# A change to a kernel

A Trainium2 kernel in Tile. Each change is traced through the code before it is run; then its result is given, and at the end why.

## The inputs

From the reference program:

~~~python
D_MODEL = 1024
BATCH = 1
SEQ = 2048
DEPTH = 1
GRID_W = 64
CTX_LEN = 256
D_MIX = D_MODEL
EPS = 1e-6
A_GROUPS = 4
A_WIDTH = D_MIX // 2
A_GROUP_DIM = A_WIDTH // A_GROUPS
CHUNK_A = 128
ROWS_PER_CHUNK = CHUNK_A // GRID_W
B_HEADS = 4
B_WIDTH = D_MIX - A_WIDTH
B_DV = B_WIDTH // B_HEADS
B_DK = B_DV // 2
B_KEY_WIDTH = B_HEADS * B_DK
GATE_RANK = 16
GATE_TAU = 16.0
CHUNK_B = 64
N_GROUPS = 8
EXPERTS_PER_GROUP = 8
N_EXPERTS = N_GROUPS * EXPERTS_PER_GROUP
TOP_K = 2
D_EXPERT = D_MODEL // 2
MOE_BLOCK = 128
OFF_AU = 0
OFF_AV = OFF_AU + A_WIDTH
OFF_BQ = OFF_AV + A_WIDTH
OFF_BR = OFF_BQ + B_KEY_WIDTH
OFF_BK = OFF_BR + B_WIDTH
OFF_BV = OFF_BK + B_KEY_WIDTH
OFF_BG = OFF_BV + B_WIDTH
D_IN = OFF_BG + 2 * GATE_RANK
kernel_name = 'hymba_gmlp_gla_hmoe_dit'
_drawn_inputs = setup_inputs
def setup_inputs(seed: int = 0) -> dict:
    key = jax.random.key(seed)
    ks = jax.random.split(key, 32)
    L, D = DEPTH, D_MODEL
    nrm = lambda k, shape, s: jax.random.normal(k, shape, jnp.float32) * s
    return {
        'x': nrm(ks[0], (BATCH, SEQ, D), 1.0),
        'c': nrm(ks[1], (BATCH, D), 1.0),
        'ctx': nrm(ks[2], (BATCH, CTX_LEN, D), 1.0),
        'c_ctx': nrm(ks[3], (D,), 1.0),
        'w_mod': nrm(ks[4], (L, D, 6 * D), 0.5 * D ** -0.5),
        'b_mod': nrm(ks[5], (L, 6 * D), 0.01),
        'g_norm1': 1.0 + nrm(ks[6], (L, D), 0.01),
        'w_in': nrm(ks[7], (L, D, D_IN), D ** -0.5),
        'ln_v_g': 1.0 + nrm(ks[8], (L, A_WIDTH), 0.01),
        'ln_v_b': nrm(ks[9], (L, A_WIDTH), 0.01),
        'w_sp': nrm(ks[10], (L, A_GROUPS, CHUNK_A, CHUNK_A), CHUNK_A ** -0.5),
        'b_sp': 1.0 + nrm(ks[11], (L, A_GROUPS, CHUNK_A), 0.01),
        'w_gate_up': nrm(ks[12], (L, 2, GATE_RANK, B_KEY_WIDTH), GATE_RANK ** -0.5),
        'b_gate': nrm(ks[13], (L, 2, B_KEY_WIDTH), 0.01),
        'g_gla': 1.0 + nrm(ks[14], (L, B_WIDTH), 0.01),
        'w_out': nrm(ks[15], (L, D_MIX, D), D_MIX ** -0.5),
        'g_norm2': 1.0 + nrm(ks[16], (L, D), 0.01),
        'w_router_g': nrm(ks[17], (L, D, N_GROUPS), D ** -0.5),
        'b_router_g': nrm(ks[18], (L, N_GROUPS), 0.01),
        'w_router_e': nrm(ks[19], (L, D, N_EXPERTS), D ** -0.5),
        'b_router_e': nrm(ks[20], (L, N_EXPERTS), 0.01),
        'w1': nrm(ks[21], (L, N_EXPERTS, D, D_EXPERT), D ** -0.5),
        'w3': nrm(ks[22], (L, N_EXPERTS, D, D_EXPERT), D ** -0.5),
        'w2': nrm(ks[23], (L, N_EXPERTS, D_EXPERT, D), D_EXPERT ** -0.5),
        'g_final': 1.0 + nrm(ks[24], (D,), 0.01),
    }
def setup_inputs(seed=0):
    import zlib
    import numpy as np
    out = dict(_drawn_inputs(seed))
    spreads = {}
    factors = {'ctx': 6.405,
     'c_ctx': 8.0,
     'b_mod': 4.192,
     'g_norm1': 8.0,
     'ln_v_g': 8.0,
     'ln_v_b': 8.0,
     'b_sp': 8.0,
     'b_gate': 8.0,
     'g_gla': 8.0,
     'g_norm2': 8.0,
     'b_router_g': 8.0,
     'b_router_e': 25.258,
     'g_final': 31.505}
    for name, (base, spread) in spreads.items():
        noise = np.random.default_rng([zlib.crc32(name.encode()), seed]).standard_normal(out[name].shape)
        drawn = base * np.exp(spread * noise) if base else spread * noise
        out[name] = __import__('jax').numpy.asarray(drawn.astype(out[name].dtype))
    for name, factor in factors.items():
        out[name] = (out[name] * factor).astype(out[name].dtype)
    return out
~~~

## The kernel

This version passes the check below. Parts that the changes do not touch are left out, as marked.

~~~python
from contextlib import ExitStack
import concourse.bass as bass
import concourse.tile as tile
from concourse import mybir
from concourse._compat import with_exitstack
F32 = mybir.dt.float32
F32R = mybir.dt.float32r
BF = mybir.dt.bfloat16
I32 = mybir.dt.int32
U32 = mybir.dt.uint32
AF = mybir.ActivationFunctionType
OP = mybir.AluOpType
AX = mybir.AxisListType
P = 128
S, D, LC = 2048, 1024, 256
KD = D // P
NT, NCT = S // P, LC // P
NP, NCP = NT // 2, NCT // 2
H, DK, DV, CB = 4, 64, 128, 64
G, NE, EG, F = 8, 64, 8, 512
KF = F // P
EPS = 1e-6
RS_C = 2.0 ** -65.56
@with_exitstack
def kernel_body(ctx: ExitStack, tc: tile.TileContext, a: dict, out: bass.AP):
# ... lines 26 to 28 left out
    const = ctx.enter_context(tc.tile_pool(name="const", bufs=1))
    dram = ctx.enter_context(tc.tile_pool(name="dram", bufs=1, space=bass.MemoryType.DRAM))
    ps1 = ExitStack()
    psp = ps1.enter_context(tc.tile_pool(name="ps", bufs=1, space=bass.MemoryType.PSUM))
    wa = ctx.enter_context(tc.tile_pool(name="wa", bufs=14))
    wb = ctx.enter_context(tc.tile_pool(name="wb", bufs=16))
    p1s = ExitStack()
    p1k = p1s.enter_context(tc.tile_pool(name="p1k", bufs=1))
    p1x = p1s.enter_context(tc.tile_pool(name="p1x", bufs=4))
    NB = {"tp": 2, "mm": 4, "aux": 2}
    def pt(tag, shape, name):
        return psp.tile(list(shape), F32, name=name, tag=tag, bufs=NB[tag])
    def dt(name, shape):
        return dram.tile(list(shape), F32, name=name)
# ... lines 43 to 51 left out
    def rsqrt(sm, dst, src, scale, n):
        x = sm.tile([P, n], F32, name="rs_x", tag=f"rs_x{n}", bufs=2)
        t = sm.tile([P, n], F32, name="rs_t", tag=f"rs_t{n}", bufs=2)
        vec.tensor_scalar(x, src, scale, EPS, op0=OP.mult, op1=OP.add)
        vec.tensor_scalar(t.bitcast(I32), x.bitcast(I32), 1, 0x7FFFFFFF,
                          op0=OP.logical_shift_right, op1=OP.bitwise_xor)
        vec.tensor_scalar(dst, t, RS_C, None, op0=OP.mult)
        for _ in range(3):
            vec.scalar_tensor_tensor(t, dst, -0.5, dst, op0=OP.mult, op1=OP.mult)
            vec.tensor_tensor(t, t, x, op=OP.mult)
            vec.scalar_tensor_tensor(dst, t, 1.5, dst, op0=OP.add, op1=OP.mult)
    def split_w(raw, hi, lo):
        act.activation(hi, raw, AF.Copy)
        vec.tensor_tensor(lo, raw, hi.bitcast(F32), op=OP.subtract)
    def mm3(o, lh, ll, wh, wl, start, stop):
        pe.matmul(o, lh, wh, start=start, stop=False)
        pe.matmul(o, lh, wl, start=False, stop=False)
        pe.matmul(o, ll, wh, start=False, stop=stop)
    def wraw(stg, src, n, per, cols, tag="x", bufs=2):
        out_ = []
        for k0 in range(0, n, per):
            m = min(per, n - k0)
            raw = stg.tile([P, m, cols], F32, name="raw", tag=tag, bufs=bufs)
            sp.dma_start(out=raw, in_=src[:, k0:k0 + m])
            out_.append(raw)
        return out_
    def wsplit1(raw, wp, hs, ls):
        m, cols = raw.shape[1], raw.shape[2]
        hi = wp.tile([P, m, cols], F32R, name="hi", tag="w")
        lo = wp.tile([P, m, cols], F32R, name="lo", tag="w")
        split_w(raw, hi, lo)
        hs += [hi[:, i] for i in range(m)]
        ls += [lo[:, i] for i in range(m)]
    def cload(name, shape, src=None, dt=F32, p=const):
        t = p.tile(list(shape), dt, name=name)
        sp.dma_start(out=t, in_=a[name] if src is None else src)
        return t
    es = ExitStack()
    wk = es.enter_context(tc.tile_pool(name="p1a", bufs=1))
    XT = {}
    def xload(pr):
        isc = pr < 0
        XT[pr] = []
        for t in range(2):
            x = wk.tile([P, D], F32, name="x", tag="x", bufs=2)
            r0 = (2 * (pr + NCP if isc else pr) + t) * P
            sp.dma_start(out=x, in_=(a["ctx"] if isc else a["x"])[r0:r0 + P])
            XT[pr].append(x)
    cs = cload("cs", [P, KD, 2])
# ... lines 101 to 103 left out
    sig = const.tile([P, KD, 2], F32, name="sig")
    act.activation(sig, cs, AF.Silu)
    aT = const.tile([P, KD, 2], F32, name="aT")
    shT = const.tile([P, KD, 2], F32, name="shT")
    mrow = wa.tile([2, 2, 512], F32, name="mrow0", tag="w"), wa.tile([2, 2, 512], F32, name="mrow1", tag="w")
    bmod = wa.tile([2, D], F32, name="bmod0", tag="w"), wa.tile([2, D], F32, name="bmod1", tag="w")
# ... lines 110 to 112 left out
    mtile = [wb.tile([P, D], F32, name="wt", tag="w") for _ in range(2 * KD)]
# ... lines 114 to 118 left out
    wup = p1k.tile([33, H, 2, DK], F32, name="wup")
# ... lines 120 to 125 left out
    dec = p1k.tile([P, 2 * (NT + NCT), H], F32, name="dec")
# ... lines 127 to 129 left out
    zgT = [wk.tile([33, P], F32, name=f"zgT{i}") for i in range(2)]
    for z in zgT:
        vec.memset(z[32:33], 1.0)
    sf = [wk.tile([64, 512], F32, name=f"sf{i}") for i in range(2)]
    vec.memset(sf[0], 0.0)
    tt = wk.tile([P, 4, P], F32, name="tt")
    wsp = wk.tile([P, 4, P], F32, name="wsp")
    lng = wk.tile([P, 4], F32, name="lng")
    nsf = 0
    def xnorm(pr):
        ss = wk.tile([P, 2], F32, name="ss", tag="ss")
        for t in range(2):
            sq = wk.tile([P, D], BF, name="sq", tag="ke")
            act.activation(sq, XT[pr][t], AF.Square, accum_out=ss[:, t:t + 1])
        rs = wk.tile([P, 2], F32, name="rs", tag="rs")
        rsqrt(wk, rs, ss, 1.0 / D, 2)
        for t in range(2):
            vec.tensor_scalar(XT[pr][t], XT[pr][t], rs[:, t:t + 1], None, op0=OP.mult)
    XH, XL = {}, {}
    def xhl_new(pr, g):
        for X, n in ((XH, "xh"), (XL, "xl")):
            if g == 0:
                X[pr] = []
            X[pr].append(p1x.tile([P, 2, 256], F32R, name=n, tag=n))
        return XH[pr][-1], XL[pr][-1]
    def xtr(pr, g):
        isc = pr < 0
# ... lines 157 to 162 left out
        xf = wk.tile([P, 2, 256], F32, name="xf", tag="xf", bufs=2)
        j = 1 if isc else 0
        for i in range(2):
            c = 2 * g + i
# ... lines 167 to 169 left out
        if not isc:
            pool.dma_start(out=xD[pr, :, 2 * g:2 * g + 2], in_=xf)
    KG, PV, KZ, VV, LA, PB, PR, KDt, KE = ({} for _ in range(9))
    def lhs(pr, t, k):
        ts = slice(t * P, (t + 1) * P)
        return XH[pr][k // 2][:, k % 2, ts], XL[pr][k // 2][:, k % 2, ts]
    def kv_mm(pr, t, k0, k1):
        ti = 2 * pr + t
# ... lines 178 to 184 left out
        if k1 == KD:
            KZ[ti] = wk.tile([P, 288], F32, name="kz", tag="kz", bufs=2)
            act.activation(KZ[ti], KG[ti], AF.Copy)
            VV[ti] = wk.tile([P, 512], F32, name="vv", tag="vv", bufs=2)
# ... lines 189 to 191 left out
    def zg_t(ti):
        pz = pt("tp", [32, P], "pz")
        pe.transpose(pz, KZ[ti][:, 256:288], ident)
        vec.tensor_copy(zgT[ti % 2][0:32], pz)
    def lg_mm(ti):
        lg = pt("aux", [P, 512], "lg")
        pe.matmul(lg, zgT[ti % 2], wup_f, start=True, stop=True)
        LA[ti] = wk.tile([P, 512], F32, name="la", tag="la")
        e1 = wk.tile([P, 512], F32, name="e1", tag="e1")
        act.activation(e1, lg, AF.Abs)
        act.activation(e1, e1, AF.Exp, scale=-1.0)
        act.activation(e1, e1, AF.Ln, bias=1.0)
        vec.scalar_tensor_tensor(LA[ti], lg, 0.0, e1, op0=OP.min, op1=OP.subtract)
    def pb_mm(ti):
        isc = ti < 0
        ci = 2 * (ti + NCT)
        la = LA[ti]
        lav = la.rearrange("p (h d k) -> p d h k", h=H, d=2)
        pr_ = pt("aux", [P, 2, H, DK], "pr_")
        pe.matmul(pr_[:, 0], str_f, lav[:, 0], start=True, stop=True)
        pe.matmul(pr_[:, 1], str_b, lav[:, 1], start=True, stop=True)
        if not isc:
            pb = pt("aux", [P, 2, H, DK], "pb")
            pe.matmul(pb[:, 0], tri_f, lav[:, 0], start=True, stop=True)
            pe.matmul(pb[:, 1], tri_b, lav[:, 1], start=True, stop=True)
        pd = pt("tp", [P, H, 2], "pd")
        for h in range(H):
            pe.matmul(pd[:, h], la[:, h * P:(h + 1) * P], chm, start=True, stop=True)
        kk = KZ[ti][:, 0:256].rearrange("p (h k) -> p h k", h=H)
        er = wk.tile([P, 2, H, DK], F32, name="er", tag="er")
        act.activation(er, pr_, AF.Exp)
        KDt[ti] = wk.tile([P, H, 2, DK], F32, name="kd", tag="kd")
        for d in range(2):
            vec.tensor_tensor(KDt[ti][:, :, d], kk, er[:, d], op=OP.mult)
        if not isc:
            en = wk.tile([P, 2, H, DK], F32, name="en", tag="e1")
            act.activation(en, pb, AF.Exp, scale=-1.0)
            KE[ti] = wk.tile([P, H, 2, DK], F32, name="ke", tag="ke")
            for d in range(2):
                vec.tensor_tensor(KE[ti][:, :, d], kk, en[:, d], op=OP.mult)
            eb = wk.tile([P, 512], F32, name="eb", tag="eb")
# ... lines 233 to 235 left out
    def pk_tr(ti):
        pk = pt("aux", [P, 512], "pk")
        for h in range(H):
            pe.transpose(pk[:, h * P:(h + 1) * P], KE[ti][:, h].rearrange("p d k -> p (d k)"), ident)
        kt = wk.tile([P, 512], F32, name="kt", tag="kt")
        vec.tensor_copy(kt, pk)
        pool.dma_start(out=kveD[ti, :, 0:512], in_=kt)
    def pkv_mm(ti):
        nonlocal nsf
        ci = 2 * (ti + NCT)
        for c in range(2):
            cc = slice(64 * c, 64 * c + 64)
            pkv = pt("aux", [P, 512], "pkv")
            for h in range(H):
                hs = slice(h * P, (h + 1) * P)
                pe.matmul(pkv[:, hs], KDt[ti][cc, h].rearrange("p d k -> p (d k)"), VV[ti][cc, hs],
                          start=True, stop=True)
            s0, s1 = sf[nsf % 2], sf[(nsf + 1) % 2]
            nsf += 1
            if ti >= 0:
                pool.dma_start(out=sD[2 * ti + c], in_=s0)
            kb = wk.tile([P, 512], F32, name="kb", tag="kb", bufs=2)
# ... lines 258 to 263 left out
    PU, PAV, GU, GA = {}, {}, {}, {}
    def u_mm(pr, cp, i):
        if i == 0:
            PU[pr, cp] = pt("mm", [P, 2, 256], "pu")
        cs_ = slice((2 * cp + i) * P, (2 * cp + i + 1) * P)
        for k in range(KD):
            mm3(PU[pr, cp][:, i], uh[k][:, cs_], ul[k][:, cs_], XH[pr][k // 2][:, k % 2], XL[pr][k // 2][:, k % 2],
                k == 0, k == KD - 1)
    def u_gelu(pr, cp):
        GU[cp] = wk.tile([P, 2, 256], F32, name="gu", tag="gu", bufs=2)
        act.activation(GU[cp], PU[pr, cp], AF.Gelu_apprx_tanh)
    def av_mm(pr, t, k0, k1):
        if k0 == 0:
            PAV[t] = pt("mm", [P, 512], "pav")
        for k in range(k0, k1):
            lh, ll = lhs(pr, t, k)
            mm3(PAV[t], lh, ll, ah[k], al[k], k == 0, k == KD - 1)
    def av_ln(t):
        ga = GA[t] = wk.tile([P, 4, P], F32, name="ga", tag="ga", bufs=2)
        act.activation(ga, PAV[t], AF.Gelu_apprx_tanh)
        st = wk.tile([P, 4, 6], F32, name="st", tag="st")
        mv = wk.tile([P, 4, 2], F32, name="mv", tag="mv")
# ... lines 286 to 289 left out
        rs = wk.tile([P, 4], F32, name="rs4", tag="rs4")
# ... lines 291 to 293 left out
    def psx_mm(pr, t):
        ti, ga = 2 * pr + t, GA[t]
        ts = slice(t * P, (t + 1) * P)
        psx = pt("aux", [P, 4, P], "psx")
        for g in range(4):
            pe.matmul(psx[:, g], ga[:, g], wsp[:, g], start=True, stop=True)
        mf = wk.tile([P, 4, P], F32, name="mf", tag="mf")
        for g in range(4):
            vec.scalar_tensor_tensor(mf[:, g], psx[:, g], lng[:, g:g + 1], tt[:, g], op0=OP.mult, op1=OP.add)
        for cp in range(2):
            vec.tensor_tensor(mf[:, 2 * cp:2 * cp + 2], mf[:, 2 * cp:2 * cp + 2], GU[cp][:, :, ts], op=OP.mult)
        pool.dma_start(out=mxD[ti, :, 0:4], in_=mf)
# ... lines 306 to 320 left out
    vec.scalar_tensor_tensor(aT, pmt[:, KD:], 1.0, g1T[:, :, None].to_broadcast([P, KD, 2]), op0=OP.add, op1=OP.mult)
    kgs = [lambda i=i: wsplit1(raw_kg[i], wa, kgh, kgl) for i in range(3)]
    vs = [lambda i=i: wsplit1(raw_v[i], wa, vh, vl) for i in range(4)]
    for f in (kgs[0], vs[0], vs[1], kgs[1], vs[2], kgs[2], vs[3]):
        f()
# ... lines 326 to 329 left out
    def ua_load(i):
        src, k = (a["w_u"], i) if i < KD else (a["w_av"], i - KD)
        raw = wk.tile([P, 512], F32, name="raw", tag="gu" if i % 4 < 2 else "ga", bufs=2)
        sp.dma_start(out=raw, in_=src[:, k])
        raw_ua.append(raw)
    def ua_split(i):
        hs, ls = (uh, ul) if i < 4 else (ah, al)
        hi = wb.tile([P, 2, 512], F32R, name="hi", tag="w")
        lo = wb.tile([P, 2, 512], F32R, name="lo", tag="w")
        for j in range(2):
            split_w(raw_ua[2 * i + j], hi[:, j], lo[:, j])
            hs.append(hi[:, j])
            ls.append(lo[:, j])
    lnb = wk.tile([P, 512], F32, name="lnb", tag="eb")
    bsp = wk.tile([1, 512], F32, name="bsp", tag="mf")
# ... lines 345 to 366 left out
    for g in range(4):
        pe.matmul(ptt[:, g], lnb[:, g * P:(g + 1) * P], wsp[:, g], start=True, stop=False)
        pe.matmul(ptt[:, g], ones[0:1], bsp[:, g * P:(g + 1) * P], start=False, stop=True)
    vec.tensor_copy(tt, ptt)
    ua_split(3)
# ... lines 372 to 378 left out
    for pr in range(NP):
# ... lines 380 to 382 left out
        if pr:
            psx_mm(pr - 1, 0)
        else:
            pkv_mm(-1)
        kv_mm(pr, 1, 0, 2)
# ... lines 388 to 394 left out
        if nx:
            xnorm(pr + 1)
        else:
            raw_q = wraw(wk, a["w_q"], KD, 4, 256)
            raw_r = wraw(wk, a["w_r"], KD, 2, 512)
# ... lines 400 to 425 left out
    T = NT - 1
# ... lines 427 to 437 left out
    QP, RP = {}, {}
    def q_mm(ti):
        QP[ti] = pt("mm", [P, 256], "pq")
        for k in range(KD):
            mm3(QP[ti], *lhs(ti // 2, ti % 2, k), qh[k], ql[k], k == 0, k == KD - 1)
    def r_mm(ti, k0, k1):
        if k0 == 0:
            RP[ti] = pt("mm", [P, 512], "prr")
        for k in range(k0, k1):
            mm3(RP[ti], *lhs(ti // 2, ti % 2, k), rh[k], rl[k], k == 0, k == KD - 1)
# ... lines 448 to 453 left out
    for e in range(NE):
        if e + 1 < NE:
            seq += [(e + 1, k) for k in range(KD)]
        seq += [(e, KD + k) for k in range(KF)]
    W, WT = {}, []
    NW, NR = 27, 28
    def wload(n):
        for m in range(len(W), min(n, len(seq))):
            if m < NR:
                WT.append((wa if m < 14 else wb if m < NW else wk).tile([P, D], F32, name=f"we{m}", tag="w" if m < NW else f"we{m}"))
            e, k = seq[m]
            W[e, k] = WT[m % NR]
            sp.dma_start(out=W[e, k], in_=a["w_e"][e, :, k * D:(k + 1) * D])
    es = ExitStack()
    wk = es.enter_context(tc.tile_pool(name="p1c", bufs=1))
    atf = wk.tile([P, H, P], F32, name="atf")
    atb = wk.tile([P, H, P], F32, name="atb")
    pool.memset(atf, 0.0)
    pool.memset(atb, 0.0)
    sc = [wk.tile([P, 512], F32, name=f"sc{i}") for i in range(5)]
    pool.memset(sc[0][64:128], 0.0)
    nsb = 0
    def back(ci):
        nonlocal nsb
        s0, s1 = sc[nsb % 5], sc[(nsb + 1) % 5]
        nsb += 1
        kb = wk.tile([P, 512], F32, name="kbb", tag="kbb", bufs=2)
        sp.dma_start(out=kb[64:128], in_=kvbD[ci])
        for h in range(H):
            hs = slice(h * P, (h + 1) * P)
            pool.tensor_scalar(s1[64:128, hs], s0[64:128, hs], dec[64:128, ci, h:h + 1], None, op0=OP.mult)
        pool.tensor_tensor(s1[64:128], s1[64:128], kb[64:128], op=OP.add)
    KVE, SS, QE, QT, AT, SR, PO, BO, XF = ({} for _ in range(9))
    def c_x(pr):
        XF[pr] = []
        for i in range(2):
            xf = wk.tile([P, 4, 256], F32, name="xfc", tag="x", bufs=2)
            sp.dma_start(out=xf, in_=xD[pr, :, 4 * i:4 * i + 4])
            XF[pr].append(xf)
    def c_split(pr, g):
        split_w(XF[pr][g // 2][:, 2 * (g % 2):2 * (g % 2) + 2], *xhl_new(pr, g))
    def c_kv(ti):
        KVE[ti] = [wk.tile([P, 512], F32, name=f"kve{i}", tag=f"kve{i}", bufs=2) for i in range(3)]
        for i in (2, 0, 1):
            sp.dma_start(out=KVE[ti][i], in_=kveD[ti, :, i * 512:(i + 1) * 512])
    def c_st(ti):
        SS[ti] = [None, None]
        for c in (1, 0):
            n = 2 * ti + c
            SS[ti][c] = sc[nsb % 5]
            sp.dma_start(out=sc[nsb % 5][0:64], in_=sD[n])
            if n:
                back(n + 2 * NCT)
    def c_q(ti):
        pq = QP[ti]
        qe = QE[ti] = wk.tile([P, H, 2, DK], F32, name="qe", tag="qe")
        ebv = KVE[ti][2].rearrange("p (d h k) -> p d h k", d=2, h=H)
        for d in range(2):
            vec.scalar_tensor_tensor(qe[:, :, d], pq.rearrange("p (h k) -> p h k", h=H), DK ** -0.5, ebv[:, d],
                                     op0=OP.mult, op1=OP.mult)
    def c_r(ti):
        SR[ti] = wk.tile([P, 512], F32, name="sr", tag="sr", bufs=2)
        act.activation(SR[ti], RP[ti], AF.Silu)
    def c_qt(ti):
        pqt = pt("tp", [P, H, P], "pqt")
        for h in range(H):
            pe.transpose(pqt[:, h], QE[ti][:, h].rearrange("p d k -> p (d k)"), ident)
        QT[ti] = wk.tile([P, H, P], F32, name="qt", tag="qt", bufs=2)
        act.activation(QT[ti], pqt, AF.Copy)
    def c_att(ti):
# ... lines 524 to 527 left out
        for h in range(H):
            pe.matmul(paf[:, h], kt[0:64, h], qt[0:64, h], start=True, stop=True)
        for h in range(H):
            pe.matmul(pab[:, h], kt[64:128, h], qt[64:128, h], start=True, stop=True)
        vec.copy_predicated(atf, msk[:, 0:1].to_broadcast([P, H, P]), paf)
        vec.copy_predicated(atb, msk[:, 1:2].to_broadcast([P, H, P]), pab)
        AT[ti] = wk.tile([P, H, P], F32, name="at", tag="at")
        vec.tensor_tensor(AT[ti], atf, atb, op=OP.add)
    def c_o(ti):
        po = PO[ti] = pt("aux", [P, H, P], "po")
        qt = QT[ti]
        for h in range(H):
            hs = slice(h * P, (h + 1) * P)
            pe.matmul(po[:, h], AT[ti][:, h], KVE[ti][1][:, hs], start=True, stop=False, skip_group_check=True)
            for c in range(2):
                pe.matmul(po[64 * c:64 * c + 64, h], qt[:, h, 64 * c:64 * c + 64], SS[ti][c][:, hs],
                          start=False, stop=True, skip_group_check=True)
        ss = wk.tile([P, H], F32, name="ss4", tag="ss4")
        jk = wk.tile([P, H, P], BF, name="jk", tag="mfc")
        for h in range(H):
            act.activation(jk[:, h], po[:, h], AF.Square, accum_out=ss[:, h:h + 1])
        rs = wk.tile([P, H], F32, name="rs4c", tag="rs4c")
        rsqrt(wk, rs, ss, 1.0 / DV, H)
        bo = BO[ti] = wk.tile([P, H, P], F32, name="bo", tag="bo")
# ... lines 552 to 554 left out
    def c_bt(ti):
        pbt = pt("tp", [P, H, P], "pbt")
        for h in range(H):
            pe.transpose(pbt[:, h], BO[ti][:, h], ident)
        mf = wk.tile([P, H, P], F32, name="mfc", tag="mfc")
        for h in range(H):
            act.activation(mf[:, h], pbt[:, h], AF.Copy, scale=ggl[:, h:h + 1])
        pool.dma_start(out=mxD[ti, :, 4:8], in_=mf)
    MW, RO = {}, {}
    def mod2_load(i):
        for k in range(2 * i, 2 * i + 2):
            wt = MW[k // KD, k % KD] = wb.tile([P, D], F32, name="wt2", tag="w")
            sp.dma_start(out=wt, in_=a["w_modB"][k // KD, k % KD])
    macc = None
    g1b = wk.tile([P, D], F32, name="g1b")
    def mod2(i):
        nonlocal macc
        grp, k0 = i // 4, (i % 4) * 2
        if k0 == 0:
            macc = wk.tile([P, D], F32, name="macc", tag="macc")
            vec.memset(macc, 0.0)
            sp.dma_start(out=macc[0:1], in_=a["b_mod"][:, (2 + grp) * D:(3 + grp) * D])
        for k in range(k0, k0 + 2):
            wt = MW.pop((grp, k))
            vec.scalar_tensor_tensor(macc, wt, sig[:, k, 0:1], macc, op0=OP.mult, op1=OP.add)
    def mod2_mm(i):
        grp, k0 = i // 4, (i % 4) * 2
        if k0 == 6:
            bct = g1b if grp == 0 else wa.tile([P, D], F32, name="bct", tag="w")
            if grp == 2:
                gn2 = wb.tile([P, D], F32, name="gn2", tag="w")
                sp.dma_start(out=gn2, in_=a["g_norm2"].to_broadcast([P, D]))
            for j in range(2):
                c = slice(j * 512, (j + 1) * 512)
                pm = pt("mm", [P, 512], "pm2")
                pe.matmul(pm, ones, macc[:, c], start=True, stop=True)
                if grp == 2:
                    vec.scalar_tensor_tensor(bct[:, c], pm, 1.0, gn2[:, c], op0=OP.add, op1=OP.mult)
                else:
                    vec.tensor_copy(bct[:, c], pm)
            if grp:
                pool.dma_start(out=bcD[grp:grp + 1], in_=bct[0:1])
    oh_, ol_ = [], []
    def wo_load(k):
        RO[k] = wa.tile([P, D], F32, name="rawo", tag="w")
        sp.dma_start(out=RO[k], in_=a["w_o"][:, k])
        pool.tensor_tensor(RO[k], RO[k], g1b, op=OP.mult)
    def wo(k):
        raw = RO.pop(k)
        hi = wb.tile([P, D], F32R, name="hi", tag="w")
        lo = wb.tile([P, D], F32R, name="lo", tag="w")
        split_w(raw, hi, lo)
        oh_.append(hi)
        ol_.append(lo)
# ... lines 609 to 661 left out
    MX = {}
    mf = wk.tile([P, KD, P], F32, name="mfd", tag="x", bufs=2)
    sp.dma_start(out=mf, in_=mxD[T])
    MX[T] = [wa.tile([P, KD, P], F32R, name=f"mx{i}", tag="w") for i in range(2)]
# ... lines 666 to 668 left out
    coh = const.tile([P, NE], F32, name="coh")
    vec.memset(coh, 0.0)
    es = ExitStack()
    wk = es.enter_context(tc.tile_pool(name="p1d", bufs=1))
    bc = [wk.tile([P, D], F32, name=f"bc{i}") for i in range(2)]
    wr = wk.tile([P, KD, G + NE], F32, name="wr")
    br = wk.tile([P, G + NE], F32, name="br")
    XR, HH, HN, HT = ({} for _ in range(4))
    def d_load(ti):
        mf = wk.tile([P, KD, P], F32, name="mfd", tag="x", bufs=2)
        sp.dma_start(out=mf, in_=mxD[ti])
        mh = wk.tile([P, KD, P], F32R, name="mhd", tag="mhd", bufs=2)
        ml = wk.tile([P, KD, P], F32R, name="mld", tag="mld", bufs=2)
        act.activation(mh, mf, AF.Copy)
        pool.tensor_tensor(ml, mf, mh.bitcast(F32), op=OP.subtract)
        MX[ti] = mh, ml
    def d_x(ti):
        x = XR[ti] = wk.tile([P, D], F32, name="xd", tag="xd", bufs=2)
        sp.dma_start(out=x, in_=a["x"][ti * P:(ti + 1) * P])
# ... lines 688 to 692 left out
    ti_f = wk.tile([P, 512, 2], F32, name="ti_f", tag="hn")
    pool.iota(ti_f[:, :, 0].rearrange("p (a b) -> p a b", b=P), pattern=[[0, 4], [1, P]], base=S,
              channel_multiplier=0, allow_small_or_imprecise_dtypes=True)
    pool.memset(ti_f[:, :, 1], 0.0)
    for i in range(2):
        pool.dma_start(out=tabD.rearrange("(p i r) c -> i p (r c)", p=P, i=2)[i],
                       in_=ti_f.rearrange("p r c -> p (r c)"))
    zz = wk.tile([P, D], F32, name="zz", tag="hd", bufs=2)
    pool.memset(zz, 0.0)
    pool.dma_start(out=accD[S:S + P], in_=zz)
    tok = wk.tile([P, NT], F32, name="tok")
    pool.iota(tok, pattern=[[P, NT]], base=0, channel_multiplier=1, allow_small_or_imprecise_dtypes=True)
    def d_mix(ti, j):
        mh, ml = MX[ti]
        if j == 0:
            HH[ti] = wk.tile([P, D], F32, name="hd", tag="hd", bufs=2)
        c = slice(j * 512, (j + 1) * 512)
        pm = pt("mm", [P, 512], "pmx")
        for k in range(KD):
            mm3(pm, mh[:, k], ml[:, k], oh_[k][:, c], ol_[k][:, c], k == 0, k == KD - 1)
        vec.tensor_tensor(HH[ti][:, c], pm, XR[ti][:, c], op=OP.add)
    def d_norm(ti):
        h = HH[ti]
        pool.dma_start(out=accD[ti * P:(ti + 1) * P], in_=h)
        ss = wk.tile([P, 1], F32, name="ssd", tag="ssd")
        act.activation(XR[ti], h, AF.Square, accum_out=ss)
        rs = wk.tile([P, 1], F32, name="rsd", tag="rsd")
        rsqrt(wk, rs, ss, 1.0 / D, 1)
        hn = HN[ti] = wk.tile([P, D], F32, name="hn", tag="hn")
        vec.scalar_tensor_tensor(hn, h, rs, a2b, op0=OP.mult, op1=OP.mult)
        pool.tensor_tensor(hn, hn, sh2b, op=OP.add)
        pool.dma_start(out=hnD[ti * P:(ti + 1) * P], in_=hn)
    def d_tr(ti):
        ht = HT[ti] = wk.tile([P, KD, P], F32, name="ht", tag="ht")
        for q in range(2):
            tp = pt("tp", [P, 4, P], "tpd")
            for i in range(4):
                c = 4 * q + i
                pe.transpose(tp[:, i], HN[ti][:, c * P:(c + 1) * P], ident)
            act.activation(ht[:, 4 * q:4 * q + 4], tp, AF.Copy)
    RT = {}
    sm = lambda n, w=1, dt=F32: wk.tile([P, w], dt, name=n, tag=n)
    def d_route(ti):
# ... lines 736 to 739 left out
        L = wk.tile([P, G + NE], F32, name="L", tag="L")
# ... lines 741 to 748 left out
        og, mk = sm("og", 8), wk.tile([P, G, EG], F32, name="mk", tag="mk")
# ... lines 750 to 761 left out
        m2, i2, f2 = sm("m2", 8), sm("i2", 8, U32), sm("f2")
        vec.max(m2, le2)
        vec.max_index(i2, m2, le2)
        vec.tensor_copy(f2, i2[:, 0:1])
        df, e2 = sm("df"), sm("e2")
        vec.tensor_tensor(df, m2[:, 0:1], m1[:, 0:1], op=OP.subtract)
        act.activation(e2, df, AF.Exp)
        oh = [wk.tile([P, NE], F32, name=f"oh{i}", tag=f"oh{i}") for i in range(2)]
        ef = [sm("ef0"), sm("ef1")]
        for i, f in enumerate((f1, f2)):
            vec.scalar_tensor_tensor(ef[i], gif, 8.0, f, op0=OP.mult, op1=OP.add)
            vec.tensor_scalar(oh[i], iota, ef[i], None, op0=OP.is_equal)
        ot = wk.tile([P, NE], F32, name="ot", tag="ot")
        vec.tensor_tensor(ot, oh[0], oh[1], op=OP.add)
        RT[ti] = e2, se, ot, oh, ef
    def d_rank(ti):
        e2, se, ot, oh, ef = RT[ti]
        dn, g0 = sm("dn"), sm("g0")
        prk = pt("aux", [P, NE], "prk")
        pe.matmul(prk, low, ot, start=True, stop=False)
        pe.matmul(prk, ones, coh, start=False, stop=True)
        vec.scalar_tensor_tensor(dn, e2, 1.0, se, op0=OP.add, op1=OP.mult)
        vec.reciprocal(g0, dn)
        pairs = [wk.tile([P, 2], F32, name=f"pair{i}", tag=f"pair{i}", bufs=2) for i in range(2)]
        for i in range(2):
            pool.tensor_copy(pairs[i][:, 0:1], tok[:, ti:ti + 1])
        vec.tensor_copy(pairs[0][:, 1:2], g0)
        vec.tensor_tensor(pairs[1][:, 1:2], g0, e2, op=OP.mult)
        vec.tensor_tensor(coh, coh, ot, op=OP.add)
        for i in range(2):
            rk, rr, ri = sm(f"rk{i}"), sm(f"rr{i}"), wk.tile([P, 1], I32, name=f"ri{i}", tag=f"ri{i}", bufs=2)
            vec.tensor_tensor(oh[i], oh[i], prk, op=OP.mult)
            vec.tensor_reduce(rk, oh[i], axis=AX.X, op=OP.add)
            vec.scalar_tensor_tensor(rr, ef[i], float(S), rk, op0=OP.mult, op1=OP.add)
            vec.tensor_copy(ri, rr)
            pool.indirect_dma_start(out=tabD, out_offset=bass.IndirectOffsetOnAxis(ap=ri, axis=0),
                                    in_=pairs[i], in_offset=None)
    for it in range(NT):
        ti = T - it
        d_x(ti)
        if it + 1 < NT:
            d_load(ti - 1)
        if it == 4:
            wload(14)
        d_mix(ti, 0)
        if it >= 3:
            d_rank(ti + 3)
        if it >= 2:
            d_route(ti + 2)
        d_mix(ti, 1)
        if it:
            d_tr(ti + 1)
        d_norm(ti)
    d_rank(2)
    d_route(1)
    d_tr(0)
    d_rank(1)
    d_route(0)
    d_rank(0)
    es.close()
    NB2 = 2 * NE
    idx = const.tile([P, NB2], I32, name="idx")
    gate = const.tile([P, NB2], F32, name="gate")
    nblk = const.tile([1, NE], I32, name="nblk")
    which = const.tile([1, NE + 1], I32, name="which")
    ps1.close()
    es = ExitStack()
    psp = es.enter_context(tc.tile_pool(name="pse", bufs=2, space=bass.MemoryType.PSUM))
    wk = es.enter_context(tc.tile_pool(name="moe", bufs=1))
    g2b = wk.tile([P, D], F32, name="g2b")
    xgr = [wk.tile([P, D], F32R, name=f"xg{i}", tag=f"xg{i}") for i in range(2)]
    xgr.append(wb.tile([P, D], F32R, name="xg2", tag="w"))
    xqr = [wk.tile([P, D], F32R, name="xq0"), wb.tile([P, D], F32R, name="xq1", tag="w")]
    xg, xq = ([x.bitcast(F32) for x in xs] for xs in (xgr, xqr))
    y2 = wb.tile([P, D], F32, name="y2", tag="w")
    for x in xg + xq:
        pool.memset(x, 0.0)
    wload(NR)
    sp.dma_start(out=g2b, in_=bcD[3:4].to_broadcast([P, D]))
    tb = wk.tile([NE, 2 * P, 2], F32, name="tb", tag="ye")
    sp.dma_start(out=tb.rearrange("e s c -> e (s c)"), in_=tabD.rearrange("(e r) c -> e (r c)", e=NE)[:, 0:4 * P])
    pi = psp.tile([P, 2, 2, NE], F32, name="pi", tag="py")
    for b in range(2):
        for i in range(2):
            pe.transpose(pi[:, i, b], tb[:, b * P:(b + 1) * P, i], ident[0:NE, 0:NE])
    pc = psp.tile([P, NE], F32, name="pc", tag="th")
    pe.matmul(pc, ones, coh, start=True, stop=True)
    vec.tensor_copy(idx, pi[:, 0].rearrange("p b e -> p (b e)"))
    vec.tensor_copy(gate, pi[:, 1].rearrange("p b e -> p (b e)"))
    ci_ = wk.tile([1, NE], I32, name="ci_")
    vec.tensor_scalar(ci_, pc[0:1], float(P - 1), None, op0=OP.add)
    vec.tensor_scalar(nblk, ci_, 7, None, op0=OP.logical_shift_right)
    mor = wk.tile([1, NE + 2], F32, name="mor", tag="sh2")
    pair = wk.tile([1, NE + 1], F32, name="pair", tag="she")
    vec.memset(mor, 0.0)
    vec.tensor_scalar(mor[:, 1:NE + 1], pc[0:1], float(P), None, op0=OP.is_gt)
    vec.scalar_tensor_tensor(pair, mor[:, 1:], -2.0, mor[:, 0:NE + 1], op0=OP.mult, op1=OP.mult)
    vec.scalar_tensor_tensor(pair, mor[:, 0:NE + 1], 3.0, pair, op0=OP.mult, op1=OP.add)
    vec.tensor_tensor(which, pair, mor[:, 1:], op=OP.add)
    col = lambda t, e: t[:, e:e + 1]
    BOUND = "a count of at most S rows over blocks of P"
    def gath(x, ix):
        pool.indirect_dma_start(out=x, out_offset=None, in_=hnD,
                                in_offset=bass.IndirectOffsetOnAxis(ap=ix, axis=0),
                                bounds_check=S - 1, oob_is_err=False)
    xhl = [wk.tile([P, KD, P], F32R, name=n) for n in ("xhe", "xle")]
    def xprep(x, hl):
        xh, xl = hl
        tp = [psp.tile([P, 4, P], F32, name="tpe", tag="tpe") for _ in range(2)]
        for c in range(KD):
            pe.transpose(tp[c // 4][:, c % 4], x[:, c * P:(c + 1) * P], ident)
        for q in range(2):
            qs = slice(4 * q, 4 * q + 4)
            act.activation(xh[:, qs], tp[q], AF.Copy)
            vec.tensor_tensor(xl[:, qs], tp[q], xh[:, qs].bitcast(F32), op=OP.subtract)
        return hl
    def wsplit(raw, i, u, bufs):
        wh = wk.tile([P, 512], F32R, name="whe", tag="whe" + u, bufs=bufs)
        wl = wk.tile([P, 512], F32R, name="wle", tag="wle" + u, bufs=bufs)
        split_w(raw[:, i * 512:(i + 1) * 512], wh, wl)
        return wh, wl
    def splits(seq, n, split):
        pos = {v: i for i, v in enumerate(seq)}
        done, m = {}, 0
        def get(*v, n=n):
            nonlocal m
            while m < min(pos[v] + n, len(seq)):
                done[seq[m]] = split(*seq[m])
                m += 1
            return done.pop(v) if n > 1 else None
        get.split = lambda: m // 2
        return get
    LA, LX, LH = 6, 3, 4
    half = lambda l: [(e, k, i) for e, k in l for i in range(2)]
    ahead = splits(half(seq), LA, lambda e, k, i: wsplit(W[e, k], i, "", LA))
    def again(e, k0, k1):
        return splits(half([(e, k) for k in range(k0, k1)]), LX, lambda e, k, i: wsplit(W[e, k], i, "2", LX))
    def reload(e, k, i):
        wh = wk.tile([P, 512], F32R, name="whe", tag="whe2", bufs=LX)
        wl = wk.tile([P, 512], F32R, name="wle", tag="wle2", bufs=LX)
        raw = y2[:, F:]
        pool.dma_start(out=raw, in_=a["w_e"][e, :, k * D + i * 512:k * D + (i + 1) * 512])
        split_w(raw, wh, wl)
        return wh, wl
    def mm1(e, xx, ws=ahead, th=None):
        xh, xl = xx
        pa = [psp.tile([P, F], F32, name="pa", tag="pa") for _ in range(2)]
        for k in range(KD):
            if k == 2 and th is not None:
                hsplit(th, hx)
            for i in range(2):
                mm3(pa[i], xh[:, k], xl[:, k], *ws(e, k, i), k == 0, k == KD - 1)
        return pa
    def glu(pa, sh=None):
        if sh is None:
            sh = wk.tile([P, F], F32, name="she", tag="she")
        act.activation(sh, pa[0], AF.Silu)
        vec.tensor_tensor(sh, sh, pa[1], op=OP.mult)
        return sh
    hx = [wk.tile([P, KF, P], F32R, name=n) for n in ("hhe", "hle")]
    def hprep(sh, hx):
        th = psp.tile([P, KF, P], F32, name="th", tag="th")
        for i in range(KF):
            pe.transpose(th[:, i], sh[:, i * P:(i + 1) * P], ident)
        if hx is not None:
            hsplit(th, hx)
        return th
    def hsplit(th, hx):
        hh, hl = hx
        act.activation(hh, th, AF.Copy)
        vec.tensor_tensor(hl, th, hh.bitcast(F32), op=OP.subtract)
    def mm2(e, hx, py, k0, k1, ws=ahead):
        hh, hl = hx
        for k in range(k0, k1):
            for i in range(2):
                mm3(py[i], hh[:, k], hl[:, k], *ws(e, KD + k, i), k == 0, k == KF - 1)
    def pyt(tag="py"):
        return [psp.tile([P, 512], F32, name="py", tag=tag) for _ in range(2)]
    def yevac(py, gt, y=None):
        if y is None:
            y = wk.tile([P, D], F32, name="ye", tag="ye")
        for i in range(2):
            act.activation(y[:, i * 512:(i + 1) * 512], py[i], AF.Copy, scale=gt)
        pool.tensor_tensor(y, y, g2b, op=OP.mult)
        return y
    def scat(y, ix):
        pool.indirect_dma_start(out=accD, out_offset=bass.IndirectOffsetOnAxis(ap=ix, axis=0),
                                in_=y, in_offset=None, bounds_check=S + P - 1, oob_is_err=True,
                                compute_op=OP.add)
    sh2 = wk.tile([P, F], F32, name="sh2", tag="sh2")
    hx2 = [wk.tile([P, KF, P], F32R, name=n) for n in ("hh2", "hl2")]
    def more(e):
        n = nc.values_load(nblk[0:1, e:e + 1], engines=[mybir.EngineType.Pool], min_val=0, max_val=S // P,
                           skip_runtime_bounds_check_because=BOUND)
        with tc.If(n > 1, preferred_fallthrough_block=False):
            gath(xq[e % 2], col(idx, NE + e))
    def extra1(e, x, ws, sh):
        xh, xl = (t.rearrange("p (k n) -> p k n", k=KD) for t in (xgr[e % 3], xqr[e % 2]))
        tp = [psp.tile([P, 4, P], F32, name="tpx", tag="pa") for _ in range(2)]
        for c in range(KD):
            pe.transpose(tp[c // 4][:, c % 4], x[:, c * P:(c + 1) * P], ident)
        for q in range(2):
            ws(e, 0, q, n=1)
            qs = slice(4 * q, 4 * q + 4)
            act.activation(xh[:, qs], tp[q], AF.Copy)
            vec.tensor_tensor(xl[:, qs], tp[q], xh[:, qs].bitcast(F32), op=OP.subtract)
        glu(mm1(e, (xh, xl), ws), sh)
    def extra2(e, sh, hx, ws, ix, gt):
        ws(e, KD, 1, n=1)
        hprep(sh, hx)
        py = pyt("pa")
        mm2(e, hx, py, 0, KF, ws)
        scat(yevac(py, gt, y2), ix)
    def count(t, e, m):
        return nc.values_load(t[0:1, e:e + 1], min_val=0, max_val=m, skip_runtime_bounds_check_because=BOUND)
    def extras(e):
        x = xq[(e + 1) % 2]
        w = count(which, e + 1, 3)
        with tc.If(w > 0, preferred_fallthrough_block=False):
            if e >= 0:
                with tc.If(w > 1, preferred_fallthrough_block=False):
                    extra2(e, sh2, hx2, again(e, KD, KD + KF), col(idx, NE + e), col(gate, NE + e))
            if e + 1 < NE:
                with tc.If(w < 3, preferred_fallthrough_block=True):
                    extra1(e + 1, x, again(e + 1, 0, KD), sh2)
                    n = count(nblk, e + 1, S // P)
                    with tc.If(n > 2, preferred_fallthrough_block=False):
                        with tc.For_i(2, n, 1) as i:
                            tb2 = wk.tile([P, 2], F32, name="tb2")
                            pool.dma_start(out=tb2, in_=tabD[bass.ds(i * P + (e + 1) * S, P)])
                            ix2 = wk.tile([P, 1], I32, name="ix2")
                            pool.tensor_copy(ix2, tb2[:, 0:1])
                            gath(x, ix2)
                            rl2 = lambda *v, n=0: None if n else reload(*v)
                            extra1(e + 1, x, rl2, y2[:, 0:F])
                            extra2(e + 1, y2[:, 0:F], hx2, rl2, ix2, tb2[:, 1:2])
    for e in range(3):
        gath(xg[e], col(idx, e))
        if e < 2:
            more(e)
    sh = glu(mm1(0, xprep(xg[0], xhl)))
    xx = xprep(xg[1], xhl)
    th = hprep(sh, None)
    extras(-1)
    done = KD
    wload(min(done, ahead.split()) + NR)
    gath(xg[0], col(idx, 3))
    more(2)
    for e in range(NE):
        if e + 1 < NE:
            sh = glu(mm1(e + 1, xx, th=th))
        else:
            hsplit(th, hx)
        py = pyt()
        mm2(e, hx, py, 0, 1, lambda e, k, i: ahead(e, k, i, n=LH - i))
        extras(e)
        if e + 2 < NE:
            xx = xprep(xg[(e + 2) % 3], xhl)
        if e + 4 < NE:
            gath(xg[(e + 4) % 3], col(idx, e + 4))
        if e + 3 < NE:
            more(e + 3)
        done += KD + KF
        wload(min(done, ahead.split()) + NR)
        mm2(e, hx, py, 1, 2)
        wload(min(done, ahead.split()) + NR)
        mm2(e, hx, py, 2, 3)
        wload(min(done, ahead.split()) + NR)
        if e + 1 < NE:
            th = hprep(sh, None)
        mm2(e, hx, py, 3, KF)
        scat(yevac(py, col(gate, e)), col(idx, e))
    es.close()
    with tc.tile_pool(name="fin", bufs=1) as wk:
        gf = wk.tile([P, D], F32, name="gf")
        hf = [wk.tile([P, D], F32, name=f"hf{i}") for i in range(NT)]
        for h, ti in zip(hf, range(NT)):
            sp.dma_start(out=h, in_=accD[ti * P:(ti + 1) * P])
            if ti == 1:
                sp.dma_start(out=gf, in_=a["g_final"].to_broadcast([P, D]))
        for g in range(0, NT, 2):
            ss = wk.tile([P, 2], F32, name="ssf", tag="ssf", bufs=2)
            for i in range(2):
                sq = wk.tile([P, D], BF, name="sqf", tag="sqf")
                act.activation(sq, hf[g + i], AF.Square, accum_out=ss[:, i:i + 1])
            rs = wk.tile([P, 2], F32, name="rsf", tag="rsf", bufs=2)
            rsqrt(wk, rs, ss, 1.0 / D, 2)
            for i in range(2):
                h = hf[g + i]
                vec.scalar_tensor_tensor(h, h, rs[:, i:i + 1], gf, op0=OP.mult, op1=OP.mult)
                sp.dma_start(out=out[(g + i) * P:(g + i + 1) * P], in_=h)
def _layout(inp):
    import numpy as np
    A = {k: np.asarray(v) for k, v in inp.items()}
    kmaj = lambda w: w.reshape(KD, P, -1).transpose(1, 0, 2)
    z = {}
    z["x"] = A["x"].reshape(S, D)
    z["ctx"] = A["ctx"].reshape(LC, D)
    z["cs"] = np.stack([A["c"].reshape(KD, P).T, A["c_ctx"].reshape(KD, P).T], axis=-1)
    wm = A["w_mod"][0].reshape(KD, P, 6, D).transpose(2, 0, 1, 3)
    z["w_modA"], z["w_modB"] = wm[0:2], wm[2:6]
    z["b_mod"] = A["b_mod"].reshape(1, 6 * D)
    z["g1T"] = A["g_norm1"][0].reshape(KD, P).T
    w = kmaj(A["w_in"][0])
    z["w_u"], z["w_av"], z["w_q"], z["w_r"] = w[:, :, 0:512], w[:, :, 512:1024], w[:, :, 1024:1280], w[:, :, 1280:1792]
    z["w_kg"] = np.concatenate([w[:, :, 1792:2048], w[:, :, 2560:2592]], axis=2)
    z["w_v"] = w[:, :, 2048:2560]
    z["lngT"] = A["ln_v_g"][0].reshape(4, P).T
    z["ln_v_b"] = A["ln_v_b"]
    z["w_spT"] = A["w_sp"][0].transpose(2, 0, 1)
    z["b_sp"] = A["b_sp"].reshape(1, 512)
    z["w_gate_up"] = A["w_gate_up"][0]
    z["b_gate"] = A["b_gate"][0]
    z["gglT"] = A["g_gla"][0].reshape(H, P).T
    z["w_o"] = kmaj(A["w_out"][0])
    z["g_norm2"] = A["g_norm2"]
    z["w_r72"] = kmaj(np.concatenate([A["w_router_g"][0], A["w_router_e"][0]], axis=1))
    z["b_r72"] = np.concatenate([A["b_router_g"], A["b_router_e"]], axis=1)
    w13 = np.concatenate([A["w1"][0].reshape(NE, KD, P, F), A["w3"][0].reshape(NE, KD, P, F)], axis=3)
    w2 = A["w2"][0].reshape(NE, KF, P, D)
    z["w_e"] = np.concatenate([w13, w2], axis=1).transpose(0, 2, 1, 3).reshape(NE, P, 12 * D)
    z["g_final"] = A["g_final"].reshape(1, D)
    j, i = np.meshgrid(np.arange(P), np.arange(P), indexing="ij")
    same = j // CB == i // CB
    inv = 1.0 / 16.0
    z["cst"] = np.concatenate([
        (j == i) * 1.0, (same & (j <= i)) * inv, (same & (j >= i)) * inv,
        (same & (j > i)) * inv, (same & (j < i)) * inv, (j < i) * 1.0, np.ones((P, P))], axis=1).astype(np.float32)
    z["msk"] = np.stack([same & (j <= i), same & (j >= i)], axis=1).astype(np.int32)
    z["chm"] = ((np.arange(P)[:, None] // CB == np.arange(2)[None]) * inv).astype(np.float32)
    z["iota"] = np.tile(np.arange(NE, dtype=np.float32), (P, 1))
    return {k: np.ascontiguousarray(v) for k, v in z.items()}
def kernel(**inputs):
    import numpy as _np
    import concourse.bacc as _bacc
    import concourse.tile as _tile
    from concourse.bass_utils import run_bass_kernel_spmd as _run
    z = _layout(inputs)
    nc = _bacc.Bacc("TRN2", target_bir_lowering=False, num_devices=1)
    arrays, aps = {}, {}
    for name, v in z.items():
        arrays[f"in_{name}_dram"] = v
        aps[name] = nc.dram_tensor(f"in_{name}_dram", v.shape, mybir.dt.from_np(v.dtype), kind="ExternalInput").ap()
    out = nc.dram_tensor("out_0_dram", (S, D), F32, kind="ExternalOutput").ap()
    with _tile.TileContext(nc) as tc:
        kernel_body(tc, aps, out)
    r = _run(nc, [arrays], core_ids=[0])
    return _np.asarray(r.results[0]["out_0_dram"]).reshape(1, S, D)
~~~

## The check

Each version is built for the chip and then run in the instruction-level simulator with its race detector on. The run must end, and the outputs must be finite and agree with the reference within bounds. A version can fail by a data race, a semaphore race, a deadlock, NaN or inf, wrong values, a read of memory that it has not written, or a refusal by the build. The simulator fills memory that was never written with NaN and refuses most reads of bytes that still belong to an earlier tile. Tile gives a tile its slot at its first write; tiles of one tag take their slots in the order in which the code first writes them, while other ready work may be reordered; a deadlock over slots is found when the kernel is built.

## Change 1, to the kernel above

~~~diff
--- before.py
+++ after.py
@@ -885,13 +885,16 @@
         done, m = {}, 0
         def get(*v, n=n):
             nonlocal m
+            if n == 0:
+                return done[v]
             while m < min(pos[v] + n, len(seq)):
                 done[seq[m]] = split(*seq[m])
                 m += 1
             return done.pop(v) if n > 1 else None
         get.split = lambda: m // 2
+        get.drop = done.pop
         return get
-    LA, LX, LH = 6, 3, 4
+    LA, LX, LH, MID = 6, 3, 4, 2
     half = lambda l: [(e, k, i) for e, k in l for i in range(2)]
     ahead = splits(half(seq), LA, lambda e, k, i: wsplit(W[e, k], i, "", LA))
     def again(e, k0, k1):
@@ -919,8 +922,8 @@
         vec.tensor_tensor(sh, sh, pa[1], op=OP.mult)
         return sh
     hx = [wk.tile([P, KF, P], F32R, name=n) for n in ("hhe", "hle")]
-    def hprep(sh, hx):
-        th = psp.tile([P, KF, P], F32, name="th", tag="th")
+    def hprep(sh, hx, tag="pa"):
+        th = psp.tile([P, KF, P], F32, name="th", tag=tag)
         for i in range(KF):
             pe.transpose(th[:, i], sh[:, i * P:(i + 1) * P], ident)
         if hx is not None:
@@ -955,7 +958,7 @@
                            skip_runtime_bounds_check_because=BOUND)
         with tc.If(n > 1, preferred_fallthrough_block=False):
             gath(xq[e % 2], col(idx, NE + e))
-    def extra1(e, x, ws, sh):
+    def extra1(e, x, ws, sh, mid=None):
         xh, xl = (t.rearrange("p (k n) -> p k n", k=KD) for t in (xgr[e % 3], xqr[e % 2]))
         tp = [psp.tile([P, 4, P], F32, name="tpx", tag="pa") for _ in range(2)]
         for c in range(KD):
@@ -965,25 +968,26 @@
             qs = slice(4 * q, 4 * q + 4)
             act.activation(xh[:, qs], tp[q], AF.Copy)
             vec.tensor_tensor(xl[:, qs], tp[q], xh[:, qs].bitcast(F32), op=OP.subtract)
+        if mid:
+            mid()
         glu(mm1(e, (xh, xl), ws), sh)
-    def extra2(e, sh, hx, ws, ix, gt):
-        ws(e, KD, 1, n=1)
-        hprep(sh, hx)
+        hprep(sh, hx2)
+    def extra2(e, ws, ix, gt):
         py = pyt("pa")
-        mm2(e, hx, py, 0, KF, ws)
+        mm2(e, hx2, py, 0, KF, ws)
         scat(yevac(py, gt, y2), ix)
     def count(t, e, m):
         return nc.values_load(t[0:1, e:e + 1], min_val=0, max_val=m, skip_runtime_bounds_check_because=BOUND)
-    def extras(e):
+    def extras(e, mid=lambda: None):
         x = xq[(e + 1) % 2]
         w = count(which, e + 1, 3)
-        with tc.If(w > 0, preferred_fallthrough_block=False):
+        with tc.If(w > 0, preferred_fallthrough_block=False) as some:
             if e >= 0:
                 with tc.If(w > 1, preferred_fallthrough_block=False):
-                    extra2(e, sh2, hx2, again(e, KD, KD + KF), col(idx, NE + e), col(gate, NE + e))
+                    extra2(e, again(e, KD, KD + KF), col(idx, NE + e), col(gate, NE + e))
             if e + 1 < NE:
-                with tc.If(w < 3, preferred_fallthrough_block=True):
-                    extra1(e + 1, x, again(e + 1, 0, KD), sh2)
+                with tc.If(w < 3, preferred_fallthrough_block=True) as first:
+                    extra1(e + 1, x, again(e + 1, 0, KD), sh2, mid)
                     n = count(nblk, e + 1, S // P)
                     with tc.If(n > 2, preferred_fallthrough_block=False):
                         with tc.For_i(2, n, 1) as i:
@@ -994,14 +998,21 @@
                             gath(x, ix2)
                             rl2 = lambda *v, n=0: None if n else reload(*v)
                             extra1(e + 1, x, rl2, y2[:, 0:F])
-                            extra2(e + 1, y2[:, 0:F], hx2, rl2, ix2, tb2[:, 1:2])
+                            extra2(e + 1, rl2, ix2, tb2[:, 1:2])
+                        hprep(sh2, hx2)
+                with first.Else():
+                    mid()
+            else:
+                mid()
+        with some.Else():
+            mid()
     for e in range(3):
         gath(xg[e], col(idx, e))
         if e < 2:
             more(e)
     sh = glu(mm1(0, xprep(xg[0], xhl)))
     xx = xprep(xg[1], xhl)
-    th = hprep(sh, None)
+    th = hprep(sh, None, "th")
     extras(-1)
     done = KD
     wload(min(done, ahead.split()) + NR)
@@ -1014,7 +1025,10 @@
             hsplit(th, hx)
         py = pyt()
         mm2(e, hx, py, 0, 1, lambda e, k, i: ahead(e, k, i, n=LH - i))
-        extras(e)
+        extras(e, lambda: mm2(e, hx, py, 1, MID, lambda *v: ahead(*v, n=0)))
+        for k in range(1, MID):
+            for i in range(2):
+                ahead.drop((e, KD + k, i))
         if e + 2 < NE:
             xx = xprep(xg[(e + 2) % 3], xhl)
         if e + 4 < NE:
@@ -1023,12 +1037,11 @@
             more(e + 3)
         done += KD + KF
         wload(min(done, ahead.split()) + NR)
-        mm2(e, hx, py, 1, 2)
-        wload(min(done, ahead.split()) + NR)
-        mm2(e, hx, py, 2, 3)
-        wload(min(done, ahead.split()) + NR)
+        for k in range(MID, 3):
+            mm2(e, hx, py, k, k + 1)
+            wload(min(done, ahead.split()) + NR)
         if e + 1 < NE:
-            th = hprep(sh, None)
+            th = hprep(sh, None, "th")
         mm2(e, hx, py, 3, KF)
         scat(yevac(py, col(gate, e)), col(idx, e))
     es.close()
~~~

### Trace

1. The diff, hunk by hunk.
- `splits`: `n == 0` returns `done[v]` without popping or splitting; `get.drop = done.pop`; `MID = 2`. Touches the bookkeeping of tags "whe" and "wle".
- `hprep`: the PSUM tag defaults to "pa"; the main path passes "th".
- `extra1`: optional `mid()` before `mm1`, then `hprep(sh, hx2)` at the end. `extra2` loses its `sh` and `hx` arguments, its pre-split and its `hprep`.
- `extras`: takes `mid`; two `Else` blocks are added, plus a direct `mid()` when e + 1 = NE; a second `hprep(sh2, hx2)` follows the `For_i`.
- Main loop: k = 1 of `mm2` moves into `extras` as `mid`, the entries are dropped, and k = 2 stays in a loop with one `wload`.

2. Are the halves that `mid` wants already in `done`? For a middle e, number the block's halves 0..15 for `(e+1, k, i)` and 16..23 for `(e, KD+k, i)`. The last `ahead` call of `mm1(e+1)` is at 15 with n=6, so `while m < min(pos[v] + n, len(seq))` reaches m=21; halves 16..20 are split. `mm2` at k=0 asks pos 16 with n=4 (bound 20) and pos 17 with n=3 (bound 20): nothing new is split, and both are popped because n > 1. `done` then holds 18, 19 and 20. `mid` reads `(e, KD+1, 0)` and `(e, KD+1, 1)`, which are 18 and 19. Both are present.

3. First and last trips. At e=0 the same numbering applies, since `mm1(1, xx, th=th)` runs first; lines 448 to 453, which start `seq`, are partly left out, but the block after them is printed. At e=63 there is no `mm1`. The last call of e=62 is at relative 23 with n=6, so m=29 and halves 24..28 exist. Those are k=0 both, k=1 both and k=2 first half of e=63. `mid` finds 26 and 27. No KeyError. `drop` removes each of these keys once, after all uses.

4. Can a slot of "whe" be reused under `mid`? Tag bufs is LA=6. Inside `extras` no `ahead` split is issued, because n=0 returns first. The `again` splits use tags "whe2"/"wle2". The next `ahead` call is at pos 20 with n=6, which splits 21..25 into the slots of 15..19. The reads of 18 and 19 stand earlier in the code, in every branch, so a new tile waits on the release of the old one and no reader stands behind that wait. Half 20 has its own slot and is read after these splits, while 26 is not split until pos 21 is asked. Live tiles are 20..25, six in all: exactly the ring, no cycle.

5. Is a weight in `W` overwritten too soon? `wload(min(done, ahead.split()) + NR)` after `extras(e)` has m=21 relative, so `split()` is 10, as before the change. Entry 10 has only its first half split and is protected. `again(e, KD, KD + KF)` and `again(e + 1, 0, KD)` read `W` inside `extras`, before `done += KD + KF`. After k=2, m=26 gives 13, and `done` caps it at 12. `mid` reads no `W`. One `wload` fewer only delays loads; the splits 21..25 touch entries 10..12, loaded far ahead by NR=28.

6. Is k=1 accumulated exactly once on each path? `which` for index e+1 is 0 (neither), 1 (only e+1 has more), 2 (both) or 3 (only e). From `pair`: previous 1, current 1 gives -2+3+1=2; previous 1, current 0 gives 3.
- w=0: `some.Else()` runs `mid`.
- w=1: the inner `w > 1` is skipped, and `extra1` runs `mid`.
- w=2: `extra2`, then `extra1` with `mid`.
- w=3: `extra2`, then `first.Else()` runs `mid`.
- e=63: inside `some` the direct `mid()`, otherwise `some.Else()`.
The `extra1` inside `For_i` has `mid=None`. One execution on every path. For e=-1 the default returns None and both Else bodies are empty. Each Else directly follows its own If.

7. Does the accumulation group survive? k=0 gave `start` True on `py[0]` and `py[1]`, each a full 2 KiB bank of tag "py". The `mid` matmuls have start False, and stop False because k is not KF-1, so three traced copies neither open nor close a group. The Trainium skill's PSUM page says `first_mm` clears has_written bits over the whole bank. The transposes and starts inside `extras` go to tag "pa" banks, never to "py", so the partial sums stay accumulable. Two live tiles are in different banks.

8. Does `hx` still hold expert e at `mid`? It was written by `hsplit(th, hx)` in `mm1(e + 1, xx, th=th)` at k==2, or in the `else` at e=63. `extra1` calls `mm1` without `th`, so it writes no `hx`. The next write is in the following iteration.

9. PSUM space and slots. Tags py, th, pa, tpe at bufs 2 fill 8 banks; no tag is new. In `extra1` the "pa" order is tp, tp, pa, pa, th. `th` needs a pa slot released, which follows `glu`'s reads of `pa[0]` and `pa[1]`; the transposes need `sh` from that `glu` anyway. In the loop, `extra2` adds two py tiles on "pa"; the first takes a freed slot, the second waits on `hsplit` of `th`, and that wait is met before `mm2` needs `hx2`. The main pair from `mm1(e+1)` was read by `glu` before `extras`. No wait closes on itself.

10. Is `hx2` right when `extra2` reads it? `extras(e-1)` with w in {1, 2} runs `extra1(e)`, ending in `hprep(sh, hx2)`. `extras(e)` has w > 1 exactly when `mor` of e is 1, the same condition. `extra2(e)` stands before `extra1(e+1)` overwrites `hx2`. With n > 2 the loop overwrites `hx2` from `y2[:, 0:F]`, consumes it in `extra2`, and after the last trip `hprep(sh2, hx2)` restores it. That call sits within the `If(n > 2)` and after the `For_i`. `sh2` is not written in the loop, because there `sh` is `y2[:, 0:F]`.

11. Does `y2` clash in the loop? `glu` writes columns 0:512 and `hprep` reads them. `reload` uses `y2[:, F:]`. `yevac(py, gt, y2)` writes both halves only after `mm2`. The next trip's `reload` follows `scat`'s read in code order, and the back edge is a full barrier.

12. The removed `ws(e, KD, 1, n=1)` was only a prefetch. `mm2` with LX=3 at pos 0 splits 0..2 and pops 0. With `rl2` the default n=0 is its own parameter and returns None for a prefetch, else the reload: `lambda *v, n=0: None if n else reload(*v)`. `mm2` passes no n, so the pair comes back. In `extra1` the kept `ws(e, 0, q, n=1)` splits 0 and 1 into two of three slots, then pos 0 brings in 2.

13. Operands: `hprep` on "pa" is [128, 4, 128] fp32, one bank; the transposes read SBUF, and ACT and DVE read PSUM into SBUF. All legal, with one PSUM input per DVE instruction. In `extra1`, `mid` on PE reads `hx` and "whe" tiles while ACT and DVE write `xh` and `xl`: disjoint buffers.

14. Weighing. No fault followed from any step. The riskiest new access is `mid` reading `done[v]` for halves 18 and 19 inside alternate branches; it is closed by `mm1`'s look-ahead reaching m=21 and by the next split standing after `extras`. The remaining uncertainty is the empty Else bodies at e=-1, about which the code shows nothing wrong. The forecast is a pass.

Verdict before the run: it passes the check (chance of passing: 85 in 100).

### Result

The version passed the check.

## Why change 1 passed

A near version deadlocked:

~~~text
DeadlockException: Deadlock detected!
Tile th_11434 (needed by I-11302, BassTileConditionalBlock from kernel.py::984) is waiting for a slot of tag 'th' (without tag= or offset=, a tile's tag is its name) of pool 'pse' (bufs=2); only 1 of that tag's slots is held (by th_11290), but this control-flow block can't start until as many are free as its body uses.
If the tiles on a line above must be live at the same time, raise bufs= for their tag or give some of them another tag.
  line 1119, in kernel: with _tile.TileContext(nc) as tc:
~~~

From that version to this one:

~~~diff
--- before.py
+++ after.py
@@ -923,6 +923,6 @@
         return sh
     hx = [wk.tile([P, KF, P], F32R, name=n) for n in ("hhe", "hle")]
-    def hprep(sh, hx):
-        th = psp.tile([P, KF, P], F32, name="th", tag="th")
+    def hprep(sh, hx, tag="pa"):
+        th = psp.tile([P, KF, P], F32, name="th", tag=tag)
         for i in range(KF):
             pe.transpose(th[:, i], sh[:, i * P:(i + 1) * P], ident)
@@ -1013,5 +1013,5 @@
     sh = glu(mm1(0, xprep(xg[0], xhl)))
     xx = xprep(xg[1], xhl)
-    th = hprep(sh, None)
+    th = hprep(sh, None, "th")
     extras(-1)
     done = KD
@@ -1042,5 +1042,5 @@
             wload(min(done, ahead.split()) + NR)
         if e + 1 < NE:
-            th = hprep(sh, None)
+            th = hprep(sh, None, "th")
         mm2(e, hx, py, 3, KF)
         scat(yevac(py, col(gate, e)), col(idx, e))
~~~

The riskiest place is `extras(-1)`. There `th = hprep(sh, None, "th")` stands before the block, but its reader `hsplit(th, hx)` runs only in `mm1(e + 1, xx, th=th)` at e=0, after the block. One "th" slot is therefore held across the whole conditional.

The message gives the rule: a control-flow block "can't start until as many are free as its body uses". The change puts three `hprep` calls in that body: at the end of `extra1` before the loop, in the loop's `extra1`, and `hprep(sh2, hx2)` after the loop. In the near version all three used tag "th" with bufs=2. The block then needed both slots while th_11290 held one, and that tile's release lay behind the block. The holder is likely this tile; the message does not name its source line. Before the change the body had one "th" site, in `extra2`, so the one free slot was enough.

The line that keeps this version right is `def hprep(sh, hx, tag="pa")`, with the two main calls passing "th". The body now asks for no "th" slot. It asks for "pa" slots, and both are releasable before the block, because `glu` has read `pa[0]` and `pa[1]` of `mm1(0)`, and of `mm1(e + 1)` for later blocks.

On a chip. No chip run of this version is shown, and a pass in the simulator leaves that open.

The trace in hindsight. The forecast was right. Step 9 decided it, in part. It saw that the main "pa" pair is read by `glu` before `extras`, which is what lets the block start. But it judged slots tile by tile, without the rule that a block waits for all the slots its body uses, and never examined the main `th` held across `extras(-1)`.

Step 5 is false in "After k=2, m=26 gives 13": position 21 with n=6 takes m to 27 relative; 27 // 2 is still 13, and `done` caps it at 12.

The pass settles the doubt about the empty Else bodies at e=-1. The `mid` bookkeeping of steps 2, 3 and 6 recounts correctly. Step 3 calls lines 448 to 453 partly left out; they are left out entirely, which does not alter the verdict.

To carry over. When a change adds PSUM tiles inside a Tile conditional block, count the slots per tag that the whole body uses against the slots still held by other tiles, which the body does not use, written before the block and read after it, the call before the main loop included.
